# A change to a kernel

A Trainium2 kernel in Tile. Each change is traced through the code before it is run; then its result is given, and at the end why.

## The inputs

From the reference program:

~~~python
D_MODEL = 1024
BATCH = 1
SEQ = 1024
DEPTH = 1
CHUNK = 64
HEAD_DIM = 64
M_HEADS = 4
R_HEADS = 6
W_HEADS = 6
M_WIDTH = M_HEADS * HEAD_DIM
R_WIDTH = R_HEADS * HEAD_DIM
W_WIDTH = W_HEADS * HEAD_DIM
MIX_WIDTH = M_WIDTH + R_WIDTH + W_WIDTH
CONV_WIDTH = 4
W_LORA = 64
A_LORA = 64
G_LORA = 128
D_FF = -(-8 * D_MODEL // (3 * 256)) * 256
M_COLS = 4 * M_WIDTH + 2 * M_HEADS
R_COLS = 4 * R_WIDTH
W_COLS = 3 * W_WIDTH + W_LORA + A_LORA + G_LORA
P_COLS = M_COLS + R_COLS + W_COLS
RMS_EPS = 1e-6
HEAD_LN_EPS = 1e-5
RWKV_LN_EPS = 64e-5
ROPE_BASE = 10000.0
M_INIT = -1e30
kernel_name = "hybrid_mlstm_retention_rwkv7_trunk"
_first_inputs = setup_inputs
_narrow_inputs = setup_inputs
~~~

The reference program's inputs, by name, type and shape:

~~~text
x: float32 [1, 1024, 1024]
w_in: float32 [1, 1024, 3976]
ln1_g: float32 [1, 1024]
ln2_g: float32 [1, 1024]
lnf_g: float32 [1024]
m_conv: float32 [1, 4, 512]
m_b_i: float32 [1, 4]
m_b_f: float32 [1, 4]
m_ln_g: float32 [1, 256]
rw_mu: float32 [1, 1408]
rw_w0: float32 [1, 384]
rw_w_up: float32 [1, 64, 384]
rw_a0: float32 [1, 384]
rw_a_up: float32 [1, 64, 384]
rw_g_up: float32 [1, 128, 384]
rw_k_k: float32 [1, 384]
rw_k_a: float32 [1, 384]
rw_r_k: float32 [1, 384]
rw_ln_g: float32 [1, 384]
rw_ln_b: float32 [1, 384]
w_out: float32 [1, 1024, 1024]
w_gate: float32 [1, 1024, 2816]
w_up: float32 [1, 1024, 2816]
w_down: float32 [1, 2816, 1024]
~~~

## The kernel

This version passes the check below. Parts that the changes do not touch are left out, as marked.

~~~python
import math
from contextlib import ExitStack
import numpy as np
import concourse.bass as bass
import concourse.tile as tile
from concourse import mybir
from concourse._compat import with_exitstack
F32 = mybir.dt.float32
F32R = mybir.dt.float32r
AF = mybir.ActivationFunctionType
ALU = mybir.AluOpType
AX = mybir.AxisListType
PSUM = bass.MemoryType.PSUM
DRAM = bass.MemoryType.DRAM
P = 128
T = 1024
D = 1024
HF = 512
KT = 8
DH = 64
NC64 = 16
D_FF = 2816
FT = D_FF // P
EDEC = math.exp(-0.5)
M_INIT = -1e30
RMS_EPS = 1e-6
VEC = {}
_n = 0
for _name, _w in (
    ("ln1_g", 8), ("ln2_g", 8), ("lnf_g", 8), ("mu", 11), ("w0", 3), ("a0", 3), ("k_k", 3), ("k_a", 3),
    ("r_k", 3), ("ln_g", 3), ("ln_b", 3), ("m_ln_g", 2), ("conv", 16), ("b_i", 1), ("b_f", 1),
):
    VEC[_name] = (_n, _n + _w)
    _n += _w
NVEC = _n
CST = {}
_n = 0
for _name, _w in (
    ("ident", 128), ("bones", 128), ("ind", 2), ("mask_k", 64), ("mask_r", 64), ("reset", 256), ("causal", 128), ("tri", 128),
    ("qdec", 6), ("kdec", 6), ("cdec", 3), ("eps", 16),
):
    CST[_name] = (_n, _n + _w)
    _n += _w
NCST = _n
@with_exitstack
def trunk_kernel(ctx: ExitStack, tc: tile.TileContext, a: dict, out: bass.AP):
    nc = tc.nc
    V, S, G, PE, SY = nc.vector, nc.scalar, nc.gpsimd, nc.tensor, nc.sync
    const = ctx.enter_context(tc.tile_pool(name="const", bufs=1))
    act = ctx.enter_context(tc.tile_pool(name="act", bufs=4))
    dram = ctx.enter_context(tc.tile_pool(name="dram", bufs=1, space=DRAM))
    wp = ctx.enter_context(tc.tile_pool(name="wp", bufs=2))
    ev = ctx.enter_context(tc.tile_pool(name="ev", bufs=4))
    ps_a = ctx.enter_context(tc.tile_pool(name="ps_a", bufs=2, space=PSUM))
    ps_m = ctx.enter_context(tc.tile_pool(name="ps_m", bufs=2, space=PSUM))
    ps_c = ctx.enter_context(tc.tile_pool(name="ps_c", bufs=2, space=PSUM))
    ps_t = ctx.enter_context(tc.tile_pool(name="ps_t", bufs=2, space=PSUM))
    def acc_tile():
        return ps_a.tile([P, HF], F32, name="acc", tag="acc")
    def misc_tile():
        return ps_m.tile([P, HF], F32, name="misc", tag="misc")
    def chain_tile():
        return ps_c.tile([P, HF], F32, name="chain", tag="chain")
    def att_tile():
        return ps_t.tile([P, HF], F32, name="att", tag="att")
    vec = const.tile([P, NVEC], F32, name="vec")
    SY.dma_start(out=vec, in_=a["vec"])
    def vc(name, i=0):
        lo = VEC[name][0] + i
        return vec[:, lo:lo + 1]
    def cc(name):
        lo, hi = CST[name]
        return cst[:, lo:hi]
    def split_hi(hi, src, scale=1.0):
        S.activation(hi, src, AF.Copy, scale=scale)
    def split_lo(lo, src, hi, eng=None):
        (eng or V).tensor_tensor(lo, src, hi.bitcast(F32), ALU.subtract)
    def w_raw(src):
        raw = wp.tile([P, KT, P], F32, name="wraw", tag="wraw")
        SY.dma_start(out=raw, in_=src)
        return raw
    def w_split(raw, eng=None):
        hi = wp.tile([P, 1056], F32R, name="whi", tag="whi")[:, 0:1024].rearrange("p (k c) -> p k c", k=KT)
        lo = wp.tile([P, 1056], F32R, name="wlo", tag="wlo")[:, 0:1024].rearrange("p (k c) -> p k c", k=KT)
        for ks in (slice(0, 4), slice(4, 8)):
            split_hi(hi[:, ks], raw[:, ks])
            split_lo(lo[:, ks], raw[:, ks], hi[:, ks], eng)
        return hi, lo
    def load_w(src, eng=None):
        return w_split(w_raw(src), eng)
    def three(ps, hi, lo, xh, xl):
        for k in range(KT):
            PE.matmul(ps, lhsT=hi[:, k, :], rhs=xh[:, k, :], start=(k == 0), stop=False)
            PE.matmul(ps, lhsT=hi[:, k, :], rhs=xl[:, k, :], start=False, stop=False)
            PE.matmul(ps, lhsT=lo[:, k, :], rhs=xh[:, k, :], start=False, stop=(k == KT - 1))
    def rms_stats(pool, acc, ntt, tag, dst):
        ps = misc_tile()
        for t in range(ntt):
            PE.matmul(ps[:, t:t + 1], lhsT=acc[:, t * P:(t + 1) * P], rhs=ones1, start=True, stop=True)
        ms = pool.tile([P, KT], F32, name="ms", tag=f"ms{tag}")
        V.tensor_scalar(ms[:, :ntt], ps[:, :ntt], 1.0 / D, RMS_EPS, ALU.mult, ALU.add)
        G.tensor_tensor(dst[:, :ntt], ms[:, :ntt], neghalf[:, :ntt], ALU.pow)
    def rms_expand(ps, rstd, t0, n):
        for t in range(n):
            PE.matmul(ps[:, t * P:(t + 1) * P], lhsT=rstd[:, t0 + t:t0 + t + 1].broadcast_to([P, P]),
                      rhs=ident, start=True, stop=True)
    two = (0, 1)
    y_dram = [dram.tile([HF, D], F32, name=f"y_dram{h}", tag=f"y_dram{h}") for h in two]
    gate_dram = [dram.tile([KT, P, HF], F32, name=f"gate_dram{h}", tag=f"gate_dram{h}") for h in two]
    add_dram = [dram.tile([3, P, HF], F32, name=f"add_dram{h}", tag=f"add_dram{h}") for h in two]
    mqk_dram = [dram.tile([4, P, HF], F32, name=f"mqk_dram{h}", tag=f"mqk_dram{h}") for h in two]
    rqk_dram = [dram.tile([6, P, HF], F32, name=f"rqk_dram{h}", tag=f"rqk_dram{h}") for h in two]
    v_dram = [dram.tile([HF, 640], F32, name=f"v_dram{h}", tag=f"v_dram{h}") for h in two]
    GT = const.tile([P, 2, KT, 4], F32, name="GT")
    rstd = const.tile([P, KT], F32, name="rstd_x")
    rdec = const.tile([P, KT, 6], F32, name="rdec")
    RS = const.tile([P, T], F32, name="RS")
    def rows_of(q):
        return slice(q * 64, (q + 1) * 64)
    ph1 = ctx.enter_context(ExitStack())
    sb = ph1.enter_context(tc.tile_pool(name="sb", bufs=1, reuse_waits="tile"))
    at = ph1.enter_context(tc.tile_pool(name="at", bufs=1, reuse_waits="tile"))
    NT = 11
    def tmp(shape=None, name="t"):
        t = sb.tile([P, 520], F32, name=name, tag="t", bufs=NT)
        if shape is None:
            return t[:, 0:HF]
        n = int(np.prod(shape[1:]))
        v = t[:shape[0], 0:n]
        if len(shape) == 3:
            v = v.rearrange("p (a b) -> p a b", b=shape[2])
        return v
    def etmp(n=HF, name="e"):
        return ev.tile([P, 520], F32, name=name, tag="ev")[:, 0:n]
    xh = [act.tile([P, KT, HF], F32R, name="act", tag="act") for _ in two]
    xl = [act.tile([P, KT, HF], F32R, name="act", tag="act") for _ in two]
    raw0 = w_raw(a["w_cm"][0])
    sqa = [tmp(name="sqa") for _ in two]
    cst = const.tile([P, NCST], F32, name="cst")
    for h in range(2):
        sl = slice(h * HF, (h + 1) * HF)
        for k in range(KT):
            xt = etmp(name="xt")
            SY.dma_start(out=xt, in_=a["xT"][:, k, sl])
            S.activation(xh[h][:, k, :], xt, AF.Copy, scale=vc("ln1_g", k))
            V.scalar_tensor_tensor(xl[h][:, k, :], in0=xt, scalar=vc("ln1_g", k),
                                   in1=xh[h][:, k, :].bitcast(F32), op0=ALU.mult, op1=ALU.subtract)
            if k == 0:
                S.activation(sqa[h], xt, AF.Square)
            else:
                sq = tmp(name="sq")
                S.activation(sq, xt, AF.Square)
                G.tensor_tensor(sqa[h], sqa[h], sq, ALU.add)
        if h == 0:
            first_w = w_split(raw0)
            SY.dma_start(out=cst, in_=a["cst"])
    ident = cc("ident")
    neghalf = const.tile([P, 16], F32, name="neghalf")
    G.memset(neghalf, -0.5)
    ones1 = const.tile([P, 1], F32, name="ones1")
    G.memset(ones1, 1.0)
    omu = const.tile([P, 11], F32, name="omu")
    V.tensor_scalar(omu, vec[:, VEC["mu"][0]:VEC["mu"][1]], -1.0, 1.0, ALU.mult, ALU.add)
    hka = const.tile([P, 3], F32, name="hka")
    V.tensor_scalar(hka, vec[:, VEC["k_a"][0]:VEC["k_a"][1]], 0.5, None, ALU.mult)
    oka = const.tile([P, 3], F32, name="oka")
    V.tensor_scalar(oka, vec[:, VEC["k_a"][0]:VEC["k_a"][1]], -0.5, 1.0, ALU.mult, ALU.add)
    hw0 = const.tile([P, 3], F32, name="hw0")
    V.tensor_scalar(hw0, vec[:, VEC["w0"][0]:VEC["w0"][1]], 0.5, None, ALU.mult)
    ha0 = const.tile([P, 3], F32, name="ha0")
    V.tensor_scalar(ha0, vec[:, VEC["a0"][0]:VEC["a0"][1]], 0.5, None, ALU.mult)
    up = sb.tile([P, 384], F32, name="up", tag="up")
    SY.dma_start(out=up, in_=a["wa_up"])
    for h in range(2):
        rms_stats(sb, sqa[h], 4, "a", rstd[:, 4 * h:4 * h + 4])
        ps = misc_tile()
        rms_expand(ps, rstd, 4 * h, 4)
        S.copy(out=RS[:, h * HF:(h + 1) * HF], in_=ps)
    G.tensor_tensor(rdec, rstd.unsqueeze(2).broadcast_to([P, KT, 6]), cc("kdec").unsqueeze(1).broadcast_to([P, KT, 6]),
                    ALU.mult)
    def proj(idx):
        hi, lo = first_w if idx == 0 else load_w(a["w_cm"][idx], G)
        for h in range(2):
            ps = acc_tile()
            three(ps, hi, lo, xh[h], xl[h])
            yield h, ps
    def evict(ps, h, dst):
        V.tensor_tensor(dst, ps, RS[:, h * HF:(h + 1) * HF], ALU.mult)
    def shift_mix(idx, alloc_p, alloc_m):
        carry = sb.tile([P, 1], F32, name="carry", tag="carry", bufs=2)
        for h, ps in proj(idx):
            p = alloc_p()
            if h == 0:
                G.memset(p[:, 0:1], 0.0)
            else:
                G.tensor_copy(p[:, 0:1], carry)
            evict(ps, h, p[:, 1:HF + 1])
            if h == 0:
                G.tensor_copy(carry, p[:, HF:HF + 1])
            m = alloc_m()
            S.activation(m, p[:, 1:HF + 1], AF.Copy, scale=omu[:, idx:idx + 1])
            V.scalar_tensor_tensor(m, in0=p[:, 0:HF], scalar=vc("mu", idx), in1=m, op0=ALU.mult, op1=ALU.add)
            yield h, m
    wa = []
    for h, m in shift_mix(0, lambda: tmp((P, HF + 1), "rp"), lambda: sb.tile([P, HF], F32, name="wa", tag="wa", bufs=2)):
# ... lines 206 to 208 left out
    def rwkv_half(i, h, r, k, v):
        ch = slice(i * P, (i + 1) * P)
        pa = misc_tile()
        PE.matmul(pa, lhsT=up[64:128, ch], rhs=wa[h][64:128, :], start=True, stop=True)
        th = tmp(name="th")
        S.activation(th, pa, AF.Tanh, scale=0.5, bias=ha0[:, i:i + 1])
        kk = tmp(name="kk")
        S.activation(kk, k, AF.Copy, scale=vc("k_k", i))
        t1 = tmp(name="t1")
        S.activation(t1, kk, AF.Square)
        pn = misc_tile()
        for t in range(4):
            PE.matmul(pn[:, 2 * t:2 * t + 2], lhsT=t1[:, t * P:(t + 1) * P], rhs=cc("ind"), start=True, stop=True)
        rn = sb.tile([P, 8], F32, name="rn", tag="rn", bufs=2)
        V.tensor_scalar(rn, pn[:, 0:8], 1e-24, None, ALU.max)
        G.tensor_tensor(rn, rn, neghalf[:, 0:8], ALU.pow)
        S.activation(t1, th, AF.Identity, scale=hka[:, i:i + 1], bias=oka[:, i:i + 1])
        V.tensor_tensor(k, k, t1, ALU.mult)
        V.scalar_tensor_tensor(t1, in0=r, scalar=vc("r_k", i), in1=k, op0=ALU.mult, op1=ALU.mult)
        pw = misc_tile()
        PE.matmul(pw, lhsT=up[0:64, ch], rhs=wa[h][0:64, :], start=True, stop=True)
        cs = tmp(name="cs")
        S.activation(cs, pw, AF.Tanh, scale=0.5, bias=hw0[:, i:i + 1])
        V.tensor_scalar(cs, cs, 0.5, 0.5, ALU.mult, ALU.add)
        for z in (slice(0, 256), slice(256, 512)):
            V.tensor_tensor_scan(cs[:, z], data0=cc("reset"), data1=cs[:, z], initial=0.0, op0=ALU.mult, op1=ALU.add)
        er = tmp((P, 8, 65), "er")
        G.memset(er[:, :, 0:1], 1.0)
        S.activation(er[:, :, 1:65], c3(cs), AF.Exp, scale=-EDEC)
        ek = cs
        S.activation(ek, cs, AF.Exp, scale=EDEC)
        pe = misc_tile()
        for t in range(4):
            for q in range(2):
                PE.matmul(pe[rows_of(q), t * P:(t + 1) * P],
                          lhsT=rn[:, 2 * t + q:2 * t + q + 1].broadcast_to([P, 64]), rhs=ident,
                          start=True, stop=True)
        V.tensor_tensor(kk, kk, pe, ALU.mult)
        V.tensor_scalar(th, th, -0.5, -0.5, ALU.mult, ALU.add)
        V.tensor_tensor(th, th, kk, ALU.mult)
        E = sb.tile([P, 8, 2, 256], F32, name="E", tag="E", bufs=2)
        kb = sb.tile([P, 8, 2, 64], F32, name="kb", tag="kb")
# ... lines 251 to 256 left out
        for q in range(2):
            rows, orow = rows_of(q), rows_of(1 - q)
            for c0 in range(0, 8, 4):
                pgm = misc_tile()
                g4 = pgm.rearrange("p (c x) -> p c x", c=4)
                for c in range(4):
                    PE.matmul(g4[:, c, :], lhsT=kb[rows, c0 + c, :, :].rearrange("p a t -> p (a t)"),
                              rhs=E[rows, c0 + c, q, 128:256], start=True, stop=True)
                cs4 = slice(c0, c0 + 4)
                msk = cc("mask_k").unsqueeze(1).broadcast_to([P, 4, 64])
                V.tensor_tensor(E[orow, cs4, q, 192:256], g4[rows, :, 0:64], msk[rows], ALU.mult)
                V.tensor_tensor(E[orow, cs4, q, 128:192], g4[orow, :, 0:64], msk[orow], ALU.mult)
                V.tensor_tensor(E[:, cs4, q, 64:128], g4[:, :, 64:128],
                                cc("mask_r").unsqueeze(1).broadcast_to([P, 4, 64]), ALU.mult)
        dl = sb.tile([P, 8], F32, name="dl", tag="dl", bufs=3)
        G.tensor_copy(dl, er[:, :, 64])
        inv = rwkv_inverse_issue(i, h, E)
        V.tensor_tensor(kb, kb, er[:, :, 64:65].unsqueeze(3).broadcast_to([P, 8, 2, 64]), ALU.mult)
        for c0 in range(0, 8, 4):
            pt = misc_tile()
            for c in range(4):
                PE.transpose(out=pt[:, c * P:(c + 1) * P], in_=kb[:, c0 + c, :, :].rearrange("p a t -> p (a t)"),
                             identity=ident)
            S.copy(out=E[:, c0:c0 + 4, :, 0:64], in_=pt.rearrange("p (c q d) -> p c q d", c=4, q=2))
        X = sb.tile([P, 8, 2, 64], F32, name="X", tag="X", bufs=2)
        pt = misc_tile()
        for t in range(4):
            PE.transpose(out=pt[:, t * P:(t + 1) * P], in_=v[:, t * P:(t + 1) * P], identity=ident)
        p4 = pt.rearrange("p (t q d) -> p t q d", t=4, q=2)
        S.copy(out=X[64:128, 1::2, 0, :], in_=p4[64:128, :, 0, :])
        S.copy(out=X[0:64, 0::2, 1, :], in_=p4[0:64, :, 1, :])
        V.tensor_copy(X[64:128, 0::2, 0, :], p4[0:64, :, 0, :])
        V.tensor_copy(X[0:64, 1::2, 1, :], p4[64:128, :, 1, :])
        pb = misc_tile()
        PE.matmul(pb, lhsT=cc("bones"), rhs=t1, start=True, stop=True)
        V.tensor_tensor(t1, pb, v, ALU.mult)
        S.activation(t1, t1, AF.Identity, bias=vc("ln_b", i))
        SY.dma_start(out=add_dram[h][i], in_=t1)
        rwkv_inverse(i, h, E, inv)
        return dict(E=E, X=X, dl=dl)
    blk = lambda q, b: slice((1 - q) * 64 + b * 32, (1 - q) * 64 + b * 32 + 32)
    col = lambda b: slice(192 + b * 32, 224 + b * 32)
    def rwkv_inverse_issue(i, h, E):
        ab_d = dram.tile([2, 2, 8, 32, 32], F32, name="ab_d", tag=f"ab_d{i}{h}")
        for q in range(2):
            for b in range(2):
                SY.dma_start(out=ab_d[b, q].rearrange("c s t -> s c t"), in_=E[blk(q, b), :, q, col(b)])
        MN = sb.tile([64, 32, 32], F32, name="MN", tag="MN")
        R = tmp((64, 16, 32), "R")
        for g in range(2):
            SY.dma_start(out=MN[32 * g:32 * g + 32], in_=ab_d.rearrange("b q c s t -> (b q c) s t"))
        return MN, R
    def rwkv_inverse(i, h, E, inv):
        MN, R = inv
        rt = sb.tile([64, 128], F32, name="rtmp", tag="rtmp")
        for g in range(2):
            G.tensor_copy(R[32 * g:32 * g + 32], MN[32 * g:32 * g + 32, g::2, :])
        for u in range(1, 31):
            n, w = (u + 1) // 2, 31 - u
            tv = rt[:, 0:n * w].rearrange("p (s t) -> p s t", t=w)
            V.tensor_tensor(tv, R[:, 0:n, u:u + 1].broadcast_to([64, n, w]),
                            MN[:, u:u + 1, u + 1:32].broadcast_to([64, n, w]), ALU.mult)
            V.tensor_tensor(R[:, 0:n, u + 1:32], R[:, 0:n, u + 1:32], tv, ALU.add)
        r_d = dram.tile([2, 2, 8, 32, 32], F32, name="r_d", tag=f"r_d{i}{h}")
        rf = R.rearrange("p s t -> p (s t)")
        for g in range(2):
            G.memset(rf[32 * g:32 * g + 32, g::34], 1.0)
            SY.dma_start(out=r_d.rearrange("b q c (j g) t -> g (b q c) j t", g=2)[g], in_=R[32 * g:32 * g + 32])
        T11, Q = (tmp(name="tq")[:, z:z + 256].rearrange("p (c t) -> p c t", c=8) for z in (0, 256))
        pq, pr = misc_tile(), misc_tile()
        q3, r3 = (z.rearrange("p (c t) -> p c t", c=16) for z in (pq, pr))
        for q in range(2):
            for b in range(2):
                SY.dma_start(out=E[blk(q, b), :, q, col(b)], in_=r_d[b, q].rearrange("c s t -> s c t"))
            V.transpose(out=T11[blk(q, 0)], in_=E[blk(q, 0), :, q, col(0)])
        for c in range(8):
            for q in range(2):
                PE.matmul(q3[blk(q, 1), c, :], lhsT=E[blk(q, 0), c, q, col(1)], rhs=T11[blk(q, 0), c, :],
                          start=True, stop=True)
        for q in range(2):
            S.copy(out=Q[blk(q, 1)], in_=q3[blk(q, 1), 0:8])
        for c in range(8):
            for q in range(2):
                PE.matmul(r3[blk(q, 0), c, :], lhsT=Q[blk(q, 1), c, :], rhs=E[blk(q, 1), c, q, col(1)],
                          start=True, stop=True)
        for q in range(2):
            S.copy(out=E[blk(q, 0), :, q, col(1)], in_=r3[blk(q, 0), 0:8])
    def rwkv_chain(i, hv):
        st = None
        for h in range(2):
            E, X, dl = (hv[h][n] for n in ("E", "X", "dl"))
            yw = tmp((P, 8, 64), "yw")
            for c in range(8):
                first, last = h == 0 and c == 0, h == 1 and c == 7
                if first:
                    st = sb.tile([P, 64], F32, name="st", tag="st", bufs=2)
                    G.memset(st, 0.0)
                    for q in range(2):
                        G.memset(X[rows_of(q), 0, q, :], 0.0)
                chn = chain_tile()
                pm = sb.tile([P, 64], F32, name="pm", tag="pm", bufs=2)
                for q in range(2):
                    PE.matmul(chn[rows_of(1 - q), 0:64], lhsT=E[:, c, q, 128:192], rhs=X[:, c, q, :],
                              start=True, stop=True)
                V.tensor_copy(pm, chn[:, 0:64])
                for q in range(2):
                    PE.matmul(chn[rows_of(q), 64:128], lhsT=E[rows_of(1 - q), c, q, 192:256], rhs=pm[rows_of(1 - q), :],
                              start=True, stop=True)
                S.copy(out=X[0:64, c, 0, :], in_=chn[0:64, 64:128])
                V.tensor_copy(X[64:128, c, 1, :], chn[64:128, 64:128])
                for q in range(2):
                    if not last:
                        PE.matmul(chn[rows_of(q), 128:192], lhsT=E[:, c, q, 0:64], rhs=X[:, c, q, :], start=True, stop=True)
                if not last:
                    nX, n = (X, c + 1) if c < 7 else (hv[1]["X"], 0)
                    nst = sb.tile([P, 64], F32, name="st", tag="st", bufs=2)
                    for q in range(2):
                        d = rows_of(q)
                        V.scalar_tensor_tensor(nX[d, n, q, :], in0=st[d, :], scalar=dl[d, c:c + 1],
                                               in1=chn[d, 128:192], op0=ALU.mult, op1=ALU.add)
                        G.tensor_copy(nst[d, :], nX[d, n, q, :])
                for q in range(2):
                    d, o = rows_of(q), rows_of(1 - q)
                    PE.matmul(chn[o, 192:256], lhsT=E[:, c, q, 64:128], rhs=X[:, c, q, :], start=True, stop=False)
                    PE.matmul(chn[o, 192:256], lhsT=E[d, c, q, 192:256], rhs=st[d, :], start=False, stop=True)
                S.copy(out=yw[:, c, :], in_=chn[:, 192:256])
                if not last:
                    st = nst
            for q in range(2):
                cl = 640 + (2 * i + q) * 64
                SY.dma_start(out=y_dram[h][:, cl:cl + 64].rearrange("(c t) d -> t c d", t=64), in_=yw[rows_of(1 - q)])
    def rwkv_pair(i):
        rkv = [[m for _, m in shift_mix(j + i, lambda: tmp((P, HF + 1), "rp"), tmp)] for j in (2, 5, 8)]
        rwkv_chain(i, [rwkv_half(i, h, *(z[h] for z in rkv)) for h in range(2)])
    def rwkv_gate():
        gup = at.tile([P, 384], F32, name="gup", tag="ak")
        SY.dma_start(out=gup, in_=a["g_up"])
        for h, s in shift_mix(1, lambda: etmp(HF + 1, "gp"), lambda: etmp(name="sgl")):
            S.activation(s, s, AF.Tanh, scale=0.5)
            V.tensor_scalar(s, s, 0.5, 0.5, ALU.mult, ALU.add)
            for i in range(3):
                pg = att_tile()
                PE.matmul(pg, lhsT=gup[:, i * P:(i + 1) * P], rhs=s, start=True, stop=True)
                g = etmp(name="g")
                S.copy(out=g, in_=pg)
                SY.dma_start(out=gate_dram[h][5 + i], in_=g)
    def mlstm_proj(j):
        prev = None
        for h, ps in proj(11 + j):
# ... lines 406 to 411 left out
            cv = etmp(name="cv")
            S.activation(cv, p[:, 3:HF + 3], AF.Copy, scale=vc("conv", 4 * j + 3))
            for w in range(3):
                V.scalar_tensor_tensor(cv, in0=p[:, w:w + HF], scalar=vc("conv", 4 * j + w), in1=cv,
                                       op0=ALU.mult, op1=ALU.add)
            th = etmp(name="mth")
# ... lines 418 to 422 left out
    def v_proj(g):
        n, c0 = ((264, 0), (256, 264), (128, 520))[g]
        his, los = [], []
        for k0 in (0, 4):
            raw = wp.tile([P, 4, n], F32, name="vraw", tag="wraw")
            SY.dma_start(out=raw, in_=a["w_tm"][:, k0:k0 + 4, c0:c0 + n])
            hi = wp.tile([P, 1056], F32R, name="vhi", tag="whi")[:, 0:4 * n].rearrange("p (k c) -> p k c", k=4)
            lo = wp.tile([P, 1056], F32R, name="vlo", tag="wlo")[:, 0:4 * n].rearrange("p (k c) -> p k c", k=4)
# ... lines 431 to 434 left out
        for t in range(KT):
# ... lines 436 to 447 left out
            else:
                nh, h0 = n // 64, 4 * (g - 1)
                V.tensor_tensor(vt.rearrange("p (h d) -> p h d", d=64), o.rearrange("p (h d) -> p h d", d=64),
                                rdec[:, t, h0:h0 + nh].unsqueeze(2).broadcast_to([P, nh, 64]), ALU.mult)
                SY.dma_start(out=v_dram[h][ts, 256 * g:256 * g + n], in_=vt)
    def ret_proj(j):
        for h, ps in proj(15 + j):
            x = etmp(name="rx")
            evict(ps, h, x)
            SY.dma_start(out=rqk_dram[h][j], in_=x)
    def gate_proj(j):
        for h, ps in proj(21 + j):
            x = etmp(name="gx")
            evict(ps, h, x)
            th = etmp(name="gth")
            S.activation(th, x, AF.Tanh, scale=0.5)
            V.tensor_scalar(th, th, 0.5, 0.5, ALU.mult, ALU.add)
            if j < 2:
                V.tensor_scalar(th, th, vc("m_ln_g", j), None, ALU.mult)
            else:
                V.tensor_tensor(th, th, x, ALU.mult)
            SY.dma_start(out=gate_dram[h][j], in_=th)
    mg = {}
    def aq_tile(name):
        return at.tile([P, 768], F32, name=name, tag="aq", bufs=2)
    def aw_tile(name):
        return at.tile([P, 768], F32, name=name, tag="aw", bufs=2)
    def av_tile(name):
        return at.tile([P, 384], F32, name=name, tag="av", bufs=2)
    def mlstm_gates():
        lanes = aq_tile("gl")[0:32].rearrange("p (n t) -> p n t", n=6)
        ones, gi, gf, t0, t1, gg = (lanes[:, n] for n in range(6))
        G.memset(ones, 1.0)
        pt = att_tile()
        for w in range(2):
            PE.transpose(out=pt[0:32, w * P:(w + 1) * P], in_=GT[:, w].rearrange("p c h -> p (c h)"), identity=ident)
        V.tensor_scalar(gi, pt[0:32, 0:P], vc("b_i")[0:32], None, ALU.add)
        V.tensor_scalar(gf, pt[0:32, P:2 * P], vc("b_f")[0:32], None, ALU.add)
        V.scalar_tensor_tensor(t0, in0=gf, scalar=-1.0, in1=gf, op0=ALU.mult, op1=ALU.min)
        S.activation(t0, t0, AF.Exp)
        S.activation(t0, t0, AF.Ln, bias=1.0)
        V.scalar_tensor_tensor(t0, in0=gf, scalar=0.0, in1=t0, op0=ALU.min, op1=ALU.subtract)
        V.tensor_tensor_scan(gf, data0=ones, data1=t0, initial=0.0, op0=ALU.mult, op1=ALU.add)
        V.tensor_tensor(gg, gi, gf, ALU.subtract)
        V.tensor_tensor_scan(t1, data0=ones, data1=gg, initial=M_INIT, op0=ALU.mult, op1=ALU.max)
        bl_d = dram.tile([2, 32], F32, name="bl_d", tag="bl_d")
        SY.dma_start(out=bl_d[0].unsqueeze(1), in_=t1[:, P - 1:P])
        SY.dma_start(out=bl_d[1].unsqueeze(1), in_=gf[:, P - 1:P])
        m2 = at.tile([4, 2, 8], F32, name="m2", tag="m2")
        for w in range(2):
            SY.dma_start(out=m2[:, w], in_=bl_d[w].rearrange("(c h) -> h c", h=4))
        mp = at.tile([4, 9], F32, name="mp4", tag="mp4")
        G.memset(mp[:, 0:1], M_INIT)
        V.tensor_tensor_scan(mp[:, 1:9], data0=m2[:, 0], data1=m2[:, 1], initial=M_INIT, op0=ALU.max, op1=ALU.add)
        mp_d = dram.tile([32], F32, name="mp_d", tag="mp_d")
        SY.dma_start(out=mp_d.rearrange("(c h) -> h c", h=4), in_=mp[:, 0:8])
        mpl = at.tile([32, 1], F32, name="mpl", tag="mpl")
        SY.dma_start(out=mpl, in_=mp_d.unsqueeze(1))
        V.tensor_scalar(t1, t1, mpl, None, ALU.max)
        ng = at.tile([32, 1], F32, name="ngl", tag="ngl")
        V.tensor_scalar(ng, t1[:, P - 1:P], -1.0, None, ALU.mult)
        g_d = dram.tile([32, P], F32, name="g_d", tag="g_d")
        SY.dma_start(out=g_d, in_=t1)
        V.tensor_tensor(gf, gf, t1, ALU.add)
        S.activation(gf, gf, AF.Exp, scale=-1.0)
        S.activation(gi, t1, AF.Exp, scale=-1.0, bias=mpl)
        S.activation(t0, gg, AF.Exp, bias=ng)
        V.tensor_scalar(t0, t0, 0.125, None, ALU.mult)
        dec = at.tile([32, 1], F32, name="dec", tag="dec")
        S.activation(dec, mpl, AF.Exp, bias=ng)
        d_d = dram.tile([32], F32, name="d_d", tag="d_d")
        SY.dma_start(out=d_d.unsqueeze(1), in_=dec)
        decr = at.tile([P, 8, 2], F32, name="decr", tag="decr")
        dv = d_d.rearrange("(c p q) -> q c p", q=2, p=2)
        for q in range(2):
            SY.dma_start(out=decr[rows_of(q)], in_=dv[q].unsqueeze(0).broadcast_to([64, 8, 2]))
        tok = at.tile([P, 4, 8, 4], F32, name="gtok", tag="gtok")
        pt = att_tile()
        for w, z in enumerate((gg, gf, gi, t0)):
            PE.transpose(out=pt[:, w * 32:(w + 1) * 32], in_=z, identity=ident[0:32, 0:32])
        S.copy(out=tok, in_=pt[:, 0:P].rearrange("p (w c h) -> p w c h", w=4, c=8))
        mg.update(g_d=g_d, decr=decr, gs=tok[:, 0], emr=tok[:, 1], iw=tok[:, 2], sw=tok[:, 3])
    CS, RR = {}, {}
    def chunk_of(c):
        return c // 4, slice((c % 4) * P, (c % 4) * P + P)
    def mlstm_chunk(c):
        h2, sl = chunk_of(c)
        mq = aq_tile("mq")[:, 0:512].rearrange("p (k t) -> p k t", k=4)
        SY.dma_start(out=mq, in_=mqk_dram[h2][:, :, sl].rearrange("k p t -> p k t"))
        MV = av_tile("MV")[:, 0:260].rearrange("p (h d) -> p h d", h=4)
        G.memset(MV[:, :, 64:65], 1.0)
        SY.dma_start(out=MV[:, :, 0:64], in_=v_dram[h2][sl, 0:256].rearrange("p (h d) -> p h d", d=64))
        w = aw_tile("grep")[:, 0:512].rearrange("p (h t) -> p h t", h=4)
        SY.dma_start(out=w, in_=mg["g_d"][4 * c:4 * c + 4, :].unsqueeze(0).broadcast_to([P, 4, P]))
        G.tensor_tensor(w, w, cc("causal").unsqueeze(1).broadcast_to([P, 4, P]), ALU.add)
        for h in range(4):
            S.activation(w[:, h, :], w[:, h, :], AF.Exp, scale=-1.0, bias=mg["gs"][:, c, h:h + 1])
        hh = at.tile([P, 4, 65], F32, name="hh", tag="hh")
        y = at.tile([P, 4, 64], F32, name="my", tag="ay", bufs=1)
        for q in range(2):
            rows = rows_of(q)
            pss = att_tile()
            for p in range(2):
                PE.matmul(pss[:, p * P:(p + 1) * P], lhsT=mq[rows, 2 + p, :], rhs=mq[rows, p, :], start=True, stop=True)
            wq = w[:, q::2, :]
            V.scalar_tensor_tensor(wq, in0=pss[:, 0:256].rearrange("p (a b) -> p a b", a=2), scalar=0.125, in1=wq,
                                   op0=ALU.mult, op1=ALU.mult)
            po = att_tile()
            p4 = po[:, 0:260].rearrange("p (w a e) -> p w a e", w=2, a=2)
            for p in range(2):
                PE.matmul(p4[:, 0, p, :], lhsT=w[:, 2 * p + q, :], rhs=MV[:, 2 * p + q, :], start=True, stop=True)
                if c:
                    PE.matmul(p4[:, 1, p, :], lhsT=mq[rows, p, :], rhs=CS["t"][rows, p, :], start=True, stop=True)
            dst = hh[:, q::2, :]
            if c:
                V.tensor_tensor(dst, p4[:, 1], mg["iw"][:, c, q::2].unsqueeze(2).broadcast_to([P, 2, 65]), ALU.mult)
                V.tensor_tensor(dst, dst, p4[:, 0], ALU.add)
            else:
                V.tensor_copy(dst, p4[:, 0])
        dn = at.tile([P, 4], F32, name="dn", tag="dn", bufs=2)
        V.scalar_tensor_tensor(dn, in0=hh[:, :, 64], scalar=-1.0, in1=hh[:, :, 64], op0=ALU.mult, op1=ALU.max)
        V.tensor_tensor(dn, dn, mg["emr"][:, c, :], ALU.max)
        V.reciprocal(dn, dn)
        V.tensor_tensor(y, hh[:, :, 0:64], dn.unsqueeze(2).broadcast_to([P, 4, 64]), ALU.mult)
        SY.dma_start(out=y_dram[h2][sl, 0:256], in_=y.rearrange("p h d -> p (h d)"))
        if c == KT - 1:
            return
        pk = att_tile()
        for p in range(2):
            PE.transpose(out=pk[:, p * P:(p + 1) * P], in_=mq[:, 2 + p, :], identity=ident)
        ks = at.tile([P, 384], F32, name="mks", tag="ak")[:, 0:256].rearrange("p (h d) -> p h d", d=64)
        V.tensor_tensor(ks, pk[:, 0:256].rearrange("p (h d) -> p h d", d=64),
                        mg["sw"][:, c, :].unsqueeze(2).broadcast_to([P, 4, 64]), ALU.mult)
        pc = att_tile()
        p3 = pc[:, 0:130].rearrange("p (a e) -> p a e", a=2)
        for p in range(2):
            for q in range(2):
                PE.matmul(p3[rows_of(q), p, :], lhsT=ks[:, 2 * p + q, :], rhs=MV[:, 2 * p + q, :], start=True, stop=True)
        nw = at.tile([P, 2, 65], F32, name="CS", tag="CS", bufs=2)
        if c == 0:
# ... lines 588 to 593 left out
    def ret_chunk(c):
        h2, sl = chunk_of(c)
        rq = aq_tile("rq")[:, 0:768].rearrange("p (k t) -> p k t", k=6)
        rs = aw_tile("rs")[:, 0:768].rearrange("p (k t) -> p k t", k=6)
        rot = at.tile([P, 2, P], F32, name="rot", tag="rot")
        SY.dma_start(out=rot, in_=a["rot"][:, :, c * P:(c + 1) * P])
        src = rqk_dram[h2][:, :, sl].rearrange("k p t -> p k t")
        SY.dma_start(out=rq, in_=src)
        for b in range(4):
            SY.dma_start(out=rs[b * 32:(b + 1) * 32], in_=src[(b ^ 1) * 32:(b ^ 1) * 32 + 32])
        RV = av_tile("RV")
        SY.dma_start(out=RV, in_=v_dram[h2][sl, 256:640])
        G.tensor_tensor(rs, rs, rot[:, 1:2, :].broadcast_to([P, 6, P]), ALU.mult)
        V.tensor_tensor(rq, rq, rot[:, 0:1, :].broadcast_to([P, 6, P]), ALU.mult)
        V.tensor_tensor(rq, rq, rs, ALU.add)
        sw = aw_tile("rsw")[:, 0:768].rearrange("p (q a t) -> p q a t", q=2, a=3)
        y = at.tile([P, 6, 64], F32, name="ry", tag="ay", bufs=1)
        for q in range(2):
            rows = rows_of(q)
            pss = att_tile()
            for p in range(3):
                PE.matmul(pss[:, p * P:(p + 1) * P], lhsT=rq[rows, 3 + p, :], rhs=rq[rows, p, :], start=True, stop=True)
            V.tensor_tensor(sw[:, q], pss[:, 0:384].rearrange("p (a j) -> p a j", a=3),
                            cc("tri").unsqueeze(1).broadcast_to([P, 3, P]), ALU.mult)
            po = att_tile()
            p3 = po[:, 0:192].rearrange("p (a e) -> p a e", a=3)
            for p in range(3):
                hd = 2 * p + q
                PE.matmul(p3[:, p, :], lhsT=sw[:, q, p, :], rhs=RV[:, hd * 64:hd * 64 + 64], start=True, stop=(c == 0))
                if c:
                    PE.matmul(p3[:, p, :], lhsT=rq[rows, p, :], rhs=RR["t"][rows, p, :], start=False, stop=True)
            V.tensor_tensor(y[:, q::2, :], p3, cc("qdec")[:, q::2].unsqueeze(2).broadcast_to([P, 3, 64]), ALU.mult)
        SY.dma_start(out=y_dram[h2][sl, 256:640], in_=y.rearrange("p h d -> p (h d)"))
        if c == KT - 1:
            return
        pk = att_tile()
        for p in range(3):
            PE.transpose(out=pk[:, p * P:(p + 1) * P], in_=rq[:, 3 + p, :], identity=ident)
        ks = at.tile([P, 384], F32, name="rks", tag="ak")
        S.copy(out=ks, in_=pk[:, 0:384])
        pr = att_tile()
        p3 = pr[:, 0:192].rearrange("p (a e) -> p a e", a=3)
        for p in range(3):
            for q in range(2):
                hd = slice((2 * p + q) * 64, (2 * p + q) * 64 + 64)
                PE.matmul(p3[rows_of(q), p, :], lhsT=ks[:, hd], rhs=RV[:, hd], start=True, stop=True)
        nw = at.tile([P, 3, 64], F32, name="RR", tag="RR", bufs=2)
        if c:
            V.tensor_tensor(nw, p3, RR["t"], ALU.add)
            G.tensor_tensor(nw, nw, cc("cdec").unsqueeze(2).broadcast_to([P, 3, 64]), ALU.mult)
        else:
            V.tensor_tensor(nw, p3, cc("cdec").unsqueeze(2).broadcast_to([P, 3, 64]), ALU.mult)
        RR["t"] = nw
    def head_norms(t, yh, yl):
        h2, sl = chunk_of(t)
        add = av_tile("add").rearrange("p (k t) -> p k t", k=3)
        SY.dma_start(out=add, in_=add_dram[h2][:, :, sl].rearrange("k p t -> p k t"))
        for j in range(2):
            y = tmp((P, 8, 64), "y")
            SY.dma_start(out=y, in_=y_dram[h2][sl, j * HF:(j + 1) * HF].rearrange("p (h d) -> p h d", d=64))
            gate = etmp(name="gate").rearrange("p (k t) -> p k t", k=4)
            SY.dma_start(out=gate, in_=gate_dram[h2][4 * j:4 * j + 4, :, sl].rearrange("k p t -> p k t"))
            mean = at.tile([P, 8], F32, name="mean", tag="mean", bufs=2)
            V.tensor_reduce(mean, y, AX.X, ALU.add)
            V.tensor_scalar(mean, mean, 1.0 / 64, None, ALU.mult)
            V.tensor_tensor(y, y, mean.unsqueeze(2).broadcast_to([P, 8, 64]), ALU.subtract)
            sq = tmp((P, 8, 64), "ysq")
            S.activation(sq, y, AF.Square)
            var = at.tile([P, 8], F32, name="var", tag="var", bufs=2)
            V.tensor_reduce(var, sq, AX.X, ALU.add)
            V.scalar_tensor_tensor(var, in0=var, scalar=1.0 / 64, in1=cc("eps")[:, 8 * j:8 * j + 8], op0=ALU.mult, op1=ALU.add)
            G.tensor_tensor(var, var, neghalf[:, 0:8], ALU.pow)
            V.tensor_tensor(y, y, var.unsqueeze(2).broadcast_to([P, 8, 64]), ALU.mult)
            pt = att_tile()
            for k in range(4):
                PE.transpose(out=pt[:, k * P:(k + 1) * P], in_=y[:, 2 * k:2 * k + 2, :].rearrange("p a d -> p (a d)"), identity=ident)
            p3 = pt.rearrange("p (k t) -> p k t", k=4)
            yt = tmp((P, 4, P), "yt")
            if j == 0:
                V.tensor_tensor(yt, p3, gate, ALU.mult)
            else:
                V.tensor_tensor(yt[:, 0, :], p3[:, 0], gate[:, 0, :], ALU.mult)
                for i in range(3):
                    V.scalar_tensor_tensor(yt[:, 1 + i, :], in0=p3[:, 1 + i], scalar=vc("ln_g", i), in1=add[:, i, :],
                                           op0=ALU.mult, op1=ALU.add)
                G.tensor_tensor(yt[:, 1:4, :], yt[:, 1:4, :], gate[:, 1:4, :], ALU.mult)
            ks = slice(4 * j, 4 * j + 4)
            split_hi(yh[:, ks, sl], yt)
            split_lo(yl[:, ks, sl], yt, yh[:, ks, sl])
    rwkv_pair(0)
    v_proj(0)
# ... lines 685 to 703 left out
    for h in range(2):
        yT.append([act.tile([P, KT, HF], F32R, name="act", tag="act") for _ in two])
# ... lines 706 to 709 left out
    x2p = ctx.enter_context(tc.tile_pool(name="x2p", bufs=1, reuse_waits="tile"))
    x2 = [x2p.tile([P, KT, HF], F32, name=f"x2_{h}", tag=f"x2_{h}") for h in range(2)]
    with ExitStack() as ph2b:
        sb = ph2b.enter_context(tc.tile_pool(name="sb2b", bufs=1, reuse_waits="tile"))
        for h in range(2):
# ... lines 715 to 721 left out
            sqa = sb.tile([P, HF], F32, name="sqa2", tag="sqa2")
            for k in range(KT):
                if k == 0:
                    S.activation(sqa, x2[h][:, k, :], AF.Square)
                else:
                    sq = sb.tile([P, HF], F32, name="sq2", tag="sq2", bufs=2)
                    S.activation(sq, x2[h][:, k, :], AF.Square)
                    V.tensor_tensor(sqa, sqa, sq, ALU.add)
            rs = sb.tile([P, 4], F32, name="rsb", tag="rsb")
            rms_stats(sb, sqa, 4, "b", rs)
            pr = misc_tile()
            rms_expand(pr, rs, 0, 4)
            hh_ = act.tile([P, KT, HF], F32R, name="act", tag="act")
            hl_ = act.tile([P, KT, HF], F32R, name="act", tag="act")
            for k in range(KT):
                t = sb.tile([P, HF], F32, name="h2t", tag="sq2", bufs=2)
                V.scalar_tensor_tensor(t, in0=x2[h][:, k, :], scalar=vc("ln2_g", k), in1=pr, op0=ALU.mult, op1=ALU.mult)
                split_hi(hh_[:, k, :], t)
                split_lo(hl_[:, k, :], t, hh_[:, k, :])
            h2h.append(hh_)
            h2l.append(hl_)
    with ExitStack() as ph3:
        sb = ph3.enter_context(tc.tile_pool(name="sb3", bufs=2, reuse_waits="tile"))
        GRP = 2
        for f0 in range(0, FT, GRP):
            ah, al, dh, dl = [], [], [], []
            for f in range(f0, f0 + GRP):
                wg = load_w(a["w_gate"][f])
                wu = load_w(a["w_up"][f])
                a_h = sb.tile([P, 2, HF], F32R, name="a_h", tag="a_h", bufs=4)
                a_l = sb.tile([P, 2, HF], F32R, name="a_l", tag="a_l", bufs=4)
# ... lines 753 to 764 left out
                d_h = sb.tile([P, KT, P], F32R, name="d_h", tag="d_h", bufs=3)
                d_l = sb.tile([P, KT, P], F32R, name="d_l", tag="d_l", bufs=3)
# ... lines 767 to 778 left out
        for h in range(2):
            sqa = sb.tile([P, HF], F32, name="sqa3", tag="sqa3", bufs=1)
# ... lines 781 to 787 left out
            rs = sb.tile([P, 4], F32, name="rsc", tag="rsc")
# ... lines 789 to 798 left out
    def put(name, val):
        lo, hi = CST[name]
        c[:, lo:hi] = np.asarray(val, f).reshape(P, hi - lo)
# ... lines 802 to 821 left out
def _layout(inp):
# ... lines 823 to 826 left out
    def tiles(cols):
        return w[:, cols].reshape(KT, P, -1).transpose(1, 0, 2)
# ... lines 829 to 845 left out
    def put(name, val):
        lo, hi = VEC[name]
        vec[:, lo:hi] = val
# ... lines 849 to 858 left out
    vec[0:32, VEC["b_i"][0]] = np.tile(g["m_b_i"][0], 8)
    vec[0:32, VEC["b_f"][0]] = np.tile(g["m_b_f"][0], 8)
# ... lines 861 to 863 left out
def kernel(**inputs):
# ... lines 865 to 869 left out
    for name, v in ar.items():
        arrays[f"in_{name}"] = v
        aps[name] = nc.dram_tensor(f"in_{name}", v.shape, mybir.dt.from_np(v.dtype), kind="ExternalInput").ap()
    o = nc.dram_tensor("out_T", (D, T), F32, kind="ExternalOutput").ap()
# ... lines 874 to 878 left out
~~~

## The check

Each version is built for the chip and then run in the instruction-level simulator with its race detector on. The run must end, and the outputs must be finite and agree with the reference within bounds. A version can fail by a data race, a semaphore race, a deadlock, NaN or inf, wrong values, a read of memory that it has not written, or a refusal by the build. The simulator fills memory that was never written with NaN and refuses most reads of bytes that still belong to an earlier tile. Tile gives a tile its slot at its first write; tiles of one tag take their slots in the order in which the code first writes them, while other ready work may be reordered; a deadlock over slots is found when the kernel is built. The race detector takes semaphore waits and drains, with what follows from them, as order. Queue order serves between TensorE's matmuls and transposes, except in the row-tile case below; on another engine it does not order a compute instruction's write after an earlier compute instruction's read, whatever the distance. It also counts as data races, when nothing orders them, two engines on one PSUM bank and 32-partition quadrant, reads included; two matmuls from different row tiles of one tiling mode into one bank and quadrant; and two Pool instructions in which different Q7 cores both read or both write the same 16 partitions, the cores being counted from each operand's start partition. A wait on an engine's compute instruction covers its earlier compute instructions. Most reads of SBUF or PSUM bytes last written under another tensor's name are refused, padding included.

## Change 1, to the kernel above

~~~diff
--- before.py
+++ after.py
@@ -120,7 +120,7 @@
     ph1 = ctx.enter_context(ExitStack())
     sb = ph1.enter_context(tc.tile_pool(name="sb", bufs=1, reuse_waits="tile"))
     at = ph1.enter_context(tc.tile_pool(name="at", bufs=1, reuse_waits="tile"))
-    NT = 11
+    NT = 10
     def tmp(shape=None, name="t"):
         t = sb.tile([P, 520], F32, name=name, tag="t", bufs=NT)
         if shape is None:
@@ -292,8 +292,7 @@
         V.tensor_tensor(t1, pb, v, ALU.mult)
         S.activation(t1, t1, AF.Identity, bias=vc("ln_b", i))
         SY.dma_start(out=add_dram[h][i], in_=t1)
-        rwkv_inverse(i, h, E, inv)
-        return dict(E=E, X=X, dl=dl)
+        return dict(E=E, X=X, dl=dl, inv=inv)
     blk = lambda q, b: slice((1 - q) * 64 + b * 32, (1 - q) * 64 + b * 32 + 32)
     col = lambda b: slice(192 + b * 32, 224 + b * 32)
     def rwkv_inverse_issue(i, h, E):
@@ -301,8 +300,8 @@
         for q in range(2):
             for b in range(2):
                 SY.dma_start(out=ab_d[b, q].rearrange("c s t -> s c t"), in_=E[blk(q, b), :, q, col(b)])
-        MN = sb.tile([64, 32, 32], F32, name="MN", tag="MN")
-        R = tmp((64, 16, 32), "R")
+        MN = sb.tile([64, 32, 32], F32, name="MN", tag="MN", bufs=1)
+        R = sb.tile([64, 16, 32], F32, name="R", tag="inv", bufs=2)
         for g in range(2):
             SY.dma_start(out=MN[32 * g:32 * g + 32], in_=ab_d.rearrange("b q c s t -> (b q c) s t"))
         return MN, R
@@ -322,7 +321,8 @@
         for g in range(2):
             G.memset(rf[32 * g:32 * g + 32, g::34], 1.0)
             SY.dma_start(out=r_d.rearrange("b q c (j g) t -> g (b q c) j t", g=2)[g], in_=R[32 * g:32 * g + 32])
-        T11, Q = (tmp(name="tq")[:, z:z + 256].rearrange("p (c t) -> p c t", c=8) for z in (0, 256))
+        tq = sb.tile([P, HF], F32, name="tq", tag="inv", bufs=2)
+        T11, Q = (tq[:, z:z + 256].rearrange("p (c t) -> p c t", c=8) for z in (0, 256))
         pq, pr = misc_tile(), misc_tile()
         q3, r3 = (z.rearrange("p (c t) -> p c t", c=16) for z in (pq, pr))
         for q in range(2):
@@ -345,7 +345,7 @@
         st = None
         for h in range(2):
             E, X, dl = (hv[h][n] for n in ("E", "X", "dl"))
-            yw = tmp((P, 8, 64), "yw")
+            yw = sb.tile([P, 8, 64], F32, name="yw", tag="inv", bufs=2)
             for c in range(8):
                 first, last = h == 0 and c == 0, h == 1 and c == 7
                 if first:
@@ -387,7 +387,10 @@
                 SY.dma_start(out=y_dram[h][:, cl:cl + 64].rearrange("(c t) d -> t c d", t=64), in_=yw[rows_of(1 - q)])
     def rwkv_pair(i):
         rkv = [[m for _, m in shift_mix(j + i, lambda: tmp((P, HF + 1), "rp"), tmp)] for j in (2, 5, 8)]
-        rwkv_chain(i, [rwkv_half(i, h, *(z[h] for z in rkv)) for h in range(2)])
+        hv = [rwkv_half(i, h, *(z[h] for z in rkv)) for h in range(2)]
+        for h in range(2):
+            rwkv_inverse(i, h, hv[h]["E"], hv[h]["inv"])
+        rwkv_chain(i, hv)
     def rwkv_gate():
         gup = at.tile([P, 384], F32, name="gup", tag="ak")
         SY.dma_start(out=gup, in_=a["g_up"])
~~~

### Trace

1. The diff, in order.
- `NT` goes from 11 to 10: SBUF tag `t` loses one [P, 520] slot.
- `rwkv_half` no longer calls `rwkv_inverse` and returns `inv`.
- `MN` gets an explicit `bufs=1` (pool `sb` already has `bufs=1`). `R` leaves tag `t` for the new tag `inv`, `bufs=2`.
- `tq` moves from `t` to `inv`, as [P, 512].
- `yw` moves from `t` to `inv`, as [P, 8, 64].
- `rwkv_pair` issues both halves, then both inverses, then the chain.

2. `MN`: does its single slot close a cycle? Half 1's DMA into `MN` must wait for every reader of half 0's `MN`. Those readers, `G.tensor_copy(R..., MN...)` and the 30-step loop, now stand later in the code. They need `MN` of half 0 (loaded), `R` of half 0 (an `inv` slot) and `rtmp`. None of them needs `MN` of half 1. Later half 1 work, such as its `kb` transposes and `X`, does not read `MN` either. Since other ready work may be reordered, inverse 0 can run past the waiting DMA, and this tag alone does not deadlock.

3. `inv` order of first writes: R0, tq0, R1, tq1, yw0, yw1. A tile takes its slot at its first write, not in `rwkv_inverse_issue`. R0 takes slot 0 and tq0 slot 1. R1 waits until R0's last reader, the `r_d` DMA, is done. tq1 waits for tq0's matmuls and `Q` reads. yw0 and yw1 follow. Each release belongs to earlier inverse work, so two slots suffice here.

4. Does `E`, `X` or `dl` run short? `E` and `X` have 2 slots and each pair keeps 2 tiles. `dl` has 3 slots. The inverse of half h still writes `E[blk, :, q, col(1)]` before the chain reads it. The `kb` transposes and the copy into `E[..., 0:64]` already preceded the inverse before, and the copy uses other columns than `col(b)`. The data flow holds.

5. Is the new layout legal? `R` is [64, 16, 32], 2048 B per partition. Its `rf` view starts at `32 * g`. `tq` and `yw` are 2048 B as well. The widths match their uses, and the PSUM tiles do not change.

6. Tag `t` with 10 slots. Before `rwkv_half` 0, six mixed tiles exist: r0, r1, k0, k1, v0, v1. The half then first-writes th, kk, t1, cs and er, in that order. er is the 11th.

7. Can anything be released before er's first write, `G.memset(er[:, :, 0:1], 1.0)`?
- r1, k1, v1: their readers lie in half 1, whose own th, kk and t1 must be first-written after er0. Held.
- v0 and t1: both are used by `V.tensor_tensor(t1, pb, v, ALU.mult)`. `pb` is a `misc` tile behind the `pgm` tiles, which read `E` and `kb`. Held.
- cs: read by the Exp that writes er. Held.
- r0, k0, th, kk: their last printed readers do not need er. The writers of `kb` and of `E[..., 128:256]` before `pgm` are left out (lines 251 to 256).

8. The printed lines prove 7 tiles including er. The other four depend on unseen lines. `er` has 65 columns and no printed reader that decays r or kk, and `ek` (in-place over cs, hence after er) also has no printed product. That points strongly to all four being held, making 11 live in 10 slots, but it is an inference. If so, er waits for slots whose releases wait for er.

9. Space: the new tag adds 2 × 2048 = 4096 B and `t` gives back 2080 B, so the growth is 2016 B per partition. Is there room? The printed pools live together in `ph1`, padded to 32 B:
- `act`: 4 × 16384 = 65536.
- `wp`: `wraw` is sized by `vraw` [4, 264] = 4224, so 3 tags × 2 × 4224 = 25344.
- `ev`: 4 × 2080 = 8320.
- `const`: vec 320, GT 256, rstd 32, rdec 192, RS 4096, cst (929 columns) 3744, neghalf 64, ones1 32, omu 64, four small ones 128: 8928.

10. `sb` before the change: t 22880, up 1536, msa 32, carry 64, wa 4096, rn 64, E 32768, kb 4096, dl 96, MN 4096, rtmp 512, X 8192, st 512, pm 512. Sum 79456.
`at`: aq 6144, aw 6144, av 3072, ak 1536, m2 64, mp4 64, mpl, ngl and dec 96, decr 64, gtok 512, hh 1056, ay 1536, dn 64, CS 1088, rot 1024, RR 1536, mean and var 128. Sum 24128.

11. Total before: 65536 + 25344 + 8320 + 8928 + 79456 + 24128 = 211712 B. The Trainium skill's SBUF page gives 224 KiB active less 16 KiB of descriptor scratch, about 208 KiB usable, which is 212992 B. The passing code leaves 1280 B. After the change the total is 211712 + 2016 = 213728 B, which is 736 B over. Left-out lines can only add tags, not remove any. The page says "about", so the margin carries that uncertainty, though the passing code fits the same count.

12. Do later pools change this? `x2p` and `sb2b` open later. `sb` and `at` open one after the other, so both are held at once with `act`, `wp`, `ev` and `const`. The peak stands.

13. Weighing: the `MN` and `inv` slot orders close by steps 2 and 3. Two faults remain, both at build. The space sum rests on printed declarations and exceeds 208 KiB by 736 B on any schedule. The shortage of `t` slots rests partly on unseen readers. The forecast is a refusal for lack of SBUF, with a slot deadlock at er's first write as the runner-up should the limit be a little larger.

Verdict before the run: the build refuses it (chance of passing: 4 in 100).

### Result

The version was refused by the build.

~~~text
ValueError: Not enough space for pool "at" with 23.5625 kb per partition, max_allocated=0 in MemoryType.SB. There was 22.6875 kb per partition left
  Pool allocated at kernel.py:122
  line 878, in kernel: trunk_kernel(tc, aps, o)
~~~

## Trying a fix

Step 11 found it: the message's 23.5625 kb is step 10's 24128 B for `at`, against 22.6875 kb (23232 B), so 896 B are missing. One `inv` slot suffices by lifetime; `cs` must join it to lift the likely `t` shortage of steps 6 to 8.

~~~diff
--- before.py
+++ after.py
@@ -228,5 +228,5 @@
         pw = misc_tile()
         PE.matmul(pw, lhsT=up[0:64, ch], rhs=wa[h][0:64, :], start=True, stop=True)
-        cs = tmp(name="cs")
+        cs = sb.tile([P, HF], F32, name="cs", tag="inv", bufs=1)
         S.activation(cs, pw, AF.Tanh, scale=0.5, bias=hw0[:, i:i + 1])
         V.tensor_scalar(cs, cs, 0.5, 0.5, ALU.mult, ALU.add)
@@ -302,5 +302,5 @@
                 SY.dma_start(out=ab_d[b, q].rearrange("c s t -> s c t"), in_=E[blk(q, b), :, q, col(b)])
         MN = sb.tile([64, 32, 32], F32, name="MN", tag="MN", bufs=1)
-        R = sb.tile([64, 16, 32], F32, name="R", tag="inv", bufs=2)
+        R = sb.tile([64, 16, 32], F32, name="R", tag="inv", bufs=1)
         for g in range(2):
             SY.dma_start(out=MN[32 * g:32 * g + 32], in_=ab_d.rearrange("b q c s t -> (b q c) s t"))
@@ -322,5 +322,5 @@
             G.memset(rf[32 * g:32 * g + 32, g::34], 1.0)
             SY.dma_start(out=r_d.rearrange("b q c (j g) t -> g (b q c) j t", g=2)[g], in_=R[32 * g:32 * g + 32])
-        tq = sb.tile([P, HF], F32, name="tq", tag="inv", bufs=2)
+        tq = sb.tile([P, HF], F32, name="tq", tag="inv", bufs=1)
         T11, Q = (tq[:, z:z + 256].rearrange("p (c t) -> p c t", c=8) for z in (0, 256))
         pq, pr = misc_tile(), misc_tile()
@@ -346,5 +346,5 @@
         for h in range(2):
             E, X, dl = (hv[h][n] for n in ("E", "X", "dl"))
-            yw = sb.tile([P, 8, 64], F32, name="yw", tag="inv", bufs=2)
+            yw = sb.tile([P, 8, 64], F32, name="yw", tag="inv", bufs=1)
             for c in range(8):
                 first, last = h == 0 and c == 0, h == 1 and c == 7
~~~

One `inv` slot frees 2048 B, more than 896. Tag `t` holds six inputs, th, kk, t1 and er: ten. The `inv` order is cs0, cs1, R0, tq0, R1, tq1, yw0, yw1; the `r_d` round trip ends R before tq begins. The risk is half 1's `MN` load, which must wait while inverse 0 proceeds, and hidden readers of `ek`, which likely lie within their own half. A pass is more likely than not. Chance of passing: 77 in 100.

The patched version passed the check.

The run confirms that the space shortage is gone and that one `inv` slot closes without a deadlock; the patched version was not run on a chip. It cures the fault but gives up the second slot: R0 waits for half 1's `cs`, and R1 for tq0. "`cs` must join it" is false: moving `er` to `inv` also leaves ten. That hunk rests on left-out lines, and its need is unproven.

## Why change 1 failed

The deciding rule is in the message: a pool must fit in the bytes left per partition when it is placed, whichever tag did the growing. Before the change `R`, `tq` and `yw` shared the slots of tag `t`, and that sharing kept 1120 B spare beside an unchanged `at`. With one `inv` slot, `t` and `inv` take 20800 + 2048 = 22848 B, 32 B less than the old `t`.

On a chip. The build refuses this version, so no program exists and nothing reaches a chip.

The trace in hindsight. The forecast was right, and steps 9 to 11 decided it: the growth of 2016 B and the size of `at` match the code and the message. False: step 11, "leaves 1280 B", is 1120 B; step 11, "736 B over", is 896 B, and step 13 repeats 736. Step 9 puts all the printed pools in `ph1`: only `sb` and `at` are entered there and the other four on `ctx`, which leaves the sum the same. The printed pools before `at` sum to 189600 B, and with 23232 B left the count ends at 212832 B, not 212992; whether a lower limit or unseen tiles take the 160 B is not shown. Step 8's slot deadlock rested on left-out lines and is not run: the patched version takes `cs` out of `t`, so at most ten `t` tiles need be live at er's first write. Its pass agrees with step 2 on `MN`.

To carry over. When a change enlarges a pool, for instance by moving tiles from a shared tag to a new tag with its own `bufs`, add up the padded bytes of every pool open at once, since the refusal can fall on a later pool that was not changed. A margin taken from an approximate capacity should be treated as uncertain, here by 160 B.
